# Overlapping the RMSNorm column sums with the last output-projection and expert matmuls, and folding the expert residual into the final accumulation

A Trainium2 kernel in raw Bass, reviewed for correctness before it was run.

## The reference

~~~python
import jax, jax.numpy as jnp
from jax import lax
import numpy as np
D_MODEL = 1024
BATCH = 1
SEQ = 512
DEPTH = 2
DEC_BATCH = 1
DEC_SEQ = 32
PAST_LEN = 1024
CHUNK = 64
N_EVEN = (DEPTH + 1) // 2
N_ODD = DEPTH // 2
D_A = D_MODEL // 2
D_B = D_MODEL // 2
CONV_A_WIDTH = 31
POOL_WINDOWS = (2, 4, 8, 16)
N_POOL_GROUPS = len(POOL_WINDOWS)
D_POOL_GROUP = D_B // N_POOL_GROUPS
POOL_BUF = max(POOL_WINDOWS) - 1
D_IN_EVEN = 2 * D_A + D_B
D_C = D_MODEL
CONV_C_WIDTH = 3
PEER_HEADS = 8
PEER_NKEYS = 128
PEER_EXPERTS = PEER_NKEYS * PEER_NKEYS
PEER_TOPK = 16
PEER_DQ = 256
PEER_DHALF = PEER_DQ // 2
PEER_BLOCK = 128
N_MOD = 6
EPS = 1e-6
kernel_name = 'hybrid_conv_pool_peer_stream_step'
def rmsnorm(x, g):
    xf = x.astype(jnp.float32)
    y = xf * lax.rsqrt(jnp.mean(xf * xf, axis=-1, keepdims=True) + EPS)
    return (y * g.astype(jnp.float32)).astype(x.dtype)
def layernorm(x, g, b):
    xf = x.astype(jnp.float32)
    mu = jnp.mean(xf, axis=-1, keepdims=True)
    var = jnp.mean(jnp.square(xf - mu), axis=-1, keepdims=True)
    y = (xf - mu) * lax.rsqrt(var + EPS)
    return (y * g.astype(jnp.float32) + b.astype(jnp.float32)).astype(x.dtype)
def depthwise_causal_conv(ext, w):
    c = ext.shape[-1]
    return lax.conv_general_dilated(ext, w[:, None, :].astype(ext.dtype), window_strides=(1,),
                                    padding='VALID', dimension_numbers=('NWC', 'WIO', 'NWC'),
                                    feature_group_count=c)
def multiscale_pool(ext, pos0, t):
    p = POOL_BUF
    xf = ext.astype(jnp.float32)
    cs = jnp.concatenate([jnp.zeros_like(xf[:, :1]), jnp.cumsum(xf, axis=1)], axis=1)
    pos = pos0 + jnp.arange(t)
    outs = []
    for gi, w in enumerate(POOL_WINDOWS):
        sl = slice(gi * D_POOL_GROUP, (gi + 1) * D_POOL_GROUP)
        s = cs[:, p + 1:p + 1 + t, sl] - cs[:, p + 1 - w:p + 1 - w + t, sl]
        cnt = jnp.minimum(w, pos + 1).astype(jnp.float32)
        outs.append(s / cnt[None, :, None])
    return jnp.concatenate(outs, axis=-1).astype(ext.dtype)
def mix_even(h, prev_a, prev_b, pos0, w_in, dw_a, db_a, ln_g, ln_b, w_pool, pool_scale, w_out):
    bsz, t, _ = h.shape
    p = h @ w_in
    a_lin, a_gate, b_in = p[..., :D_A], p[..., D_A:2 * D_A], p[..., 2 * D_A:]
    a = a_lin * jax.nn.sigmoid(a_gate)
    ext_a = jnp.concatenate([prev_a, a], axis=1)
    a_conv = depthwise_causal_conv(ext_a, dw_a) + db_a
    a_out = jax.nn.silu(layernorm(a_conv, ln_g, ln_b))
    ext_b = jnp.concatenate([prev_b, b_in], axis=1)
    pooled = (multiscale_pool(ext_b, pos0, t) - b_in).reshape(bsz, t, N_POOL_GROUPS, D_POOL_GROUP)
    b_out = jnp.einsum('btgc,gcd->btgd', pooled, w_pool).reshape(bsz, t, D_B) * pool_scale
    y = jnp.concatenate([a_out, b_out], axis=-1) @ w_out
    return y, ext_a[:, -(CONV_A_WIDTH - 1):], ext_b[:, -POOL_BUF:]
def mix_odd(h, prev_c, w_in, dw_c, w_out):
    p = h @ w_in
    bg, cg, xt = p[..., :D_C], p[..., D_C:2 * D_C], p[..., 2 * D_C:]
    ext = jnp.concatenate([prev_c, cg * xt], axis=1)
    y = (bg * depthwise_causal_conv(ext, dw_c)) @ w_out
    return y, ext[:, -(CONV_C_WIDTH - 1):]
def peer(h, wq, k1, k2, u, v):
    bsz, t, d = h.shape
    m = bsz * t
    pad = (-m) % PEER_BLOCK
    blocks = jnp.pad(h.reshape(m, d), ((0, pad), (0, 0))).reshape(-1, PEER_BLOCK, d)
    def block_fn(hb):
        q = (hb @ wq).reshape(PEER_BLOCK, PEER_HEADS, PEER_DQ)
        s1 = jnp.einsum('phd,hkd->phk', q[..., :PEER_DHALF], k1)
        s2 = jnp.einsum('phd,hkd->phk', q[..., PEER_DHALF:], k2)
        v1, i1 = lax.top_k(s1, PEER_TOPK)
        v2, i2 = lax.top_k(s2, PEER_TOPK)
        cand = (v1[..., :, None] + v2[..., None, :]).reshape(PEER_BLOCK, PEER_HEADS, PEER_TOPK * PEER_TOPK)
        cidx = (i1[..., :, None] * PEER_NKEYS + i2[..., None, :]).reshape(PEER_BLOCK, PEER_HEADS, PEER_TOPK * PEER_TOPK)
        sc, sel = lax.top_k(cand, PEER_TOPK)
        eidx = jnp.take_along_axis(cidx, sel, axis=-1)
        g = jax.nn.softmax(sc.astype(jnp.float32), axis=-1).astype(hb.dtype)
        act = jax.nn.gelu(jnp.einsum('phkd,pd->phk', u[eidx], hb))
        return jnp.einsum('phk,phkd->pd', g * act, v[eidx])
    out = lax.map(block_fn, blocks).reshape(-1, d)[:m]
    return out.reshape(bsz, t, d)
def run_trunk(x, c, prev_a, prev_b, prev_c, pos0, norm_mix_g, norm_ffn_g, w_ada, b_ada,
              w_in_even, dw_a, db_a, ln_a_g, ln_a_b, w_pool, pool_scale, w_out_even,
              w_in_odd, dw_c, w_out_odd, peer_wq, peer_k1, peer_k2, peer_u, peer_v, final_g):
    new_a, new_b, new_c = [], [], []
    c_act = jax.nn.silu(c)
    for l in range(DEPTH):
        mod = c_act @ w_ada[l] + b_ada[l]
        sh1, sc1, g1, sh2, sc2, g2 = [mm[:, None, :] for mm in jnp.split(mod, N_MOD, axis=-1)]
        h = rmsnorm(x, norm_mix_g[l]) * (1 + sc1) + sh1
        i = l // 2
        if l % 2 == 0:
            y, sa, sb = mix_even(h, prev_a[i], prev_b[i], pos0, w_in_even[i], dw_a[i], db_a[i],
                                 ln_a_g[i], ln_a_b[i], w_pool[i], pool_scale[i], w_out_even[i])
            new_a.append(sa)
            new_b.append(sb)
        else:
            y, scc = mix_odd(h, prev_c[i], w_in_odd[i], dw_c[i], w_out_odd[i])
            new_c.append(scc)
        x = x + g1 * y
        h = rmsnorm(x, norm_ffn_g[l]) * (1 + sc2) + sh2
        x = x + g2 * peer(h, peer_wq[l], peer_k1[l], peer_k2[l], peer_u[l], peer_v[l])
    return rmsnorm(x, final_g), jnp.stack(new_a), jnp.stack(new_b), jnp.stack(new_c)
def setup_inputs(seed: int = 0) -> dict:
    key = jax.random.key(seed)
    ks = jax.random.split(key, 32)
    f32 = jnp.float32
    def nrm(k, shape, scale):
        return jax.random.normal(k, shape, f32) * scale
    return {
        'x_prompt': nrm(ks[0], (BATCH, SEQ, D_MODEL), 1.0),
        'x_sample': nrm(ks[1], (DEC_BATCH, DEC_SEQ, D_MODEL), 1.0),
        'state_conv_a': nrm(ks[2], (N_EVEN, DEC_BATCH, CONV_A_WIDTH - 1, D_A), 0.5),
        'state_pool_b': nrm(ks[3], (N_EVEN, DEC_BATCH, POOL_BUF, D_B), 0.5),
        'state_conv_c': nrm(ks[4], (N_ODD, DEC_BATCH, CONV_C_WIDTH - 1, D_C), 0.5),
        'c_prompt': nrm(ks[5], (BATCH, D_MODEL), 1.0),
        'c_sample': nrm(ks[6], (DEC_BATCH, D_MODEL), 1.0),
        'norm_mix_g': 1.0 + nrm(ks[7], (DEPTH, D_MODEL), 0.05),
        'norm_ffn_g': 1.0 + nrm(ks[8], (DEPTH, D_MODEL), 0.05),
        'w_ada': nrm(ks[9], (DEPTH, D_MODEL, N_MOD * D_MODEL), 0.5 * D_MODEL ** -0.5),
        'b_ada': nrm(ks[10], (DEPTH, N_MOD * D_MODEL), 0.02),
        'w_in_even': nrm(ks[11], (N_EVEN, D_MODEL, D_IN_EVEN), D_MODEL ** -0.5),
        'dw_a': nrm(ks[12], (N_EVEN, CONV_A_WIDTH, D_A), CONV_A_WIDTH ** -0.5),
        'db_a': nrm(ks[13], (N_EVEN, D_A), 0.02),
        'ln_a_g': 1.0 + nrm(ks[14], (N_EVEN, D_A), 0.05),
        'ln_a_b': nrm(ks[15], (N_EVEN, D_A), 0.02),
        'w_pool': nrm(ks[16], (N_EVEN, N_POOL_GROUPS, D_POOL_GROUP, D_POOL_GROUP), D_POOL_GROUP ** -0.5),
        'pool_scale': 1.0 + nrm(ks[17], (N_EVEN, D_B), 0.1),
        'w_out_even': nrm(ks[18], (N_EVEN, D_A + D_B, D_MODEL), (D_A + D_B) ** -0.5),
        'w_in_odd': nrm(ks[19], (N_ODD, D_MODEL, 3 * D_C), D_MODEL ** -0.5),
        'dw_c': nrm(ks[20], (N_ODD, CONV_C_WIDTH, D_C), CONV_C_WIDTH ** -0.5),
        'w_out_odd': nrm(ks[21], (N_ODD, D_C, D_MODEL), D_C ** -0.5),
        'peer_wq': nrm(ks[22], (DEPTH, D_MODEL, PEER_HEADS * PEER_DQ), D_MODEL ** -0.5),
        'peer_k1': nrm(ks[23], (DEPTH, PEER_HEADS, PEER_NKEYS, PEER_DHALF), PEER_DHALF ** -0.5),
        'peer_k2': nrm(ks[24], (DEPTH, PEER_HEADS, PEER_NKEYS, PEER_DHALF), PEER_DHALF ** -0.5),
        'peer_u': nrm(ks[25], (DEPTH, PEER_EXPERTS, D_MODEL), D_MODEL ** -0.5),
        'peer_v': nrm(ks[26], (DEPTH, PEER_EXPERTS, D_MODEL), PEER_HEADS ** -0.5),
        'final_g': 1.0 + nrm(ks[27], (D_MODEL,), 0.05),
    }
def reference(x_prompt, x_sample, state_conv_a, state_pool_b, state_conv_c, c_prompt, c_sample,
              norm_mix_g, norm_ffn_g, w_ada, b_ada, w_in_even, dw_a, db_a, ln_a_g, ln_a_b,
              w_pool, pool_scale, w_out_even, w_in_odd, dw_c, w_out_odd,
              peer_wq, peer_k1, peer_k2, peer_u, peer_v, final_g):
    bp = x_prompt.shape[0]
    dt = x_prompt.dtype
    zero_a = jnp.zeros((N_EVEN, bp, CONV_A_WIDTH - 1, D_A), dt)
    zero_b = jnp.zeros((N_EVEN, bp, POOL_BUF, D_B), dt)
    zero_c = jnp.zeros((N_ODD, bp, CONV_C_WIDTH - 1, D_C), dt)
    y_prompt, pa_a, pa_b, pa_c = run_trunk(
        x_prompt, c_prompt, zero_a, zero_b, zero_c, 0, norm_mix_g, norm_ffn_g, w_ada, b_ada,
        w_in_even, dw_a, db_a, ln_a_g, ln_a_b, w_pool, pool_scale, w_out_even,
        w_in_odd, dw_c, w_out_odd, peer_wq, peer_k1, peer_k2, peer_u, peer_v, final_g)
    y_sample, sa_a, sa_b, sa_c = run_trunk(
        x_sample, c_sample, state_conv_a, state_pool_b, state_conv_c, PAST_LEN, norm_mix_g, norm_ffn_g,
        w_ada, b_ada, w_in_even, dw_a, db_a, ln_a_g, ln_a_b, w_pool, pool_scale, w_out_even,
        w_in_odd, dw_c, w_out_odd, peer_wq, peer_k1, peer_k2, peer_u, peer_v, final_g)
    return (y_prompt, y_sample, pa_a, pa_b, pa_c, sa_a, sa_b, sa_c)
_drawn_inputs = setup_inputs
def setup_inputs(seed=0):
    import zlib
    import numpy as np
    out = dict(_drawn_inputs(seed))
    spreads = {}
    factors = {'state_pool_b': 4.306,
     'db_a': 6.307,
     'ln_a_g': 4.324,
     'ln_a_b': 7.647,
     'norm_ffn_g': 3.044}
    for name, (base, spread) in spreads.items():
        noise = np.random.default_rng([zlib.crc32(name.encode()), seed]).standard_normal(out[name].shape)
        drawn = base * np.exp(spread * noise) if base else spread * noise
        out[name] = __import__('jax').numpy.asarray(drawn.astype(out[name].dtype))
    for name, factor in factors.items():
        out[name] = (out[name] * factor).astype(out[name].dtype)
    return out
~~~

## The kernel before

This version passed the check below.

Parts that the change does not touch are left out, as marked.

~~~python
from contextlib import ExitStack, contextmanager
import numpy as np
import concourse.bass as bass
from concourse import mybir
ALU = mybir.AluOpType
ACT = mybir.ActivationFunctionType
AX = mybir.AxisListType
F32 = mybir.dt.float32
F16 = mybir.dt.float16
U32 = mybir.dt.uint32
P = 128
D = 1024
KD = D // P
LAYERS = 2
NP_, NS_ = 512, 32
T = NP_ + NS_
HALF = T // 2
DA = 512
KA = DA // P
WA, WC = 31, 3
WINDOWS = (2, 4, 8, 16)
PB = max(WINDOWS) - 1
HEADS, NKEYS, TOPK = 8, 128, 16
NQ = 2 * HEADS
EPS = 1e-6
NEG = float(np.float32(-3.0e38))
SLOT = 4096
RING = 4
PAIRS = 4
U_SCALE, W_SCALE = 32.0, 16.0
GROUPS = NKEYS // 4
BODIES = GROUPS // 2
AHEAD = GROUPS
SUB = 8
BATCH = 2 * SUB
QBUF = 4
SAMPLE = 4
ROUTE = (SAMPLE, 0, 1, 2, 3)
SPAN = {SAMPLE: 4, 0: 7, 1: 7, 2: 6, 3: 6}
TILE_BATCHES = {t: (NS_ if t == SAMPLE else P) // BATCH for t in ROUTE}
NBATCH = sum(TILE_BATCHES.values())
ADA_SLOTS, IN_SLOTS, OUT_SLOTS, Q_SLOTS = 12, (3, 6), 2, 4
BEFORE = ((5, 4), (5 + GROUPS + 6, 4 + GROUPS + 6))
EARLY = 4
LEAD = (0, 1, 2, 4, 5)
BETWEEN = (3, 6, 7, 8, 9, 10, 11)
FREE_FROM, LAST_FREE = 9, 14
CORNER = max(WINDOWS)
EA_PAD, EB_PAD, EC_PAD = WA - 1, PB, WC - 1
EA_W, EB_W, EC_W = T + 2 * EA_PAD, T + 2 * EB_PAD, T + 2 * EC_PAD
VECTORS = [("norm_mix_g", LAYERS * KD), ("norm_ffn_g", LAYERS * KD), ("b_ada", LAYERS * 6 * KD), ("db_a", KA),
           ("ln_a_g", KA), ("ln_a_b", KA), ("pool_scale", KA), ("final_g", KD), ("dw_a", KA * WA),
           ("dw_c", KD * WC), ("c", KD * 2)]
VEC_AT = {}
VEC_N = 0
for _name, _n in VECTORS:
    VEC_AT[_name] = (VEC_N, _n)
    VEC_N += _n
class Count:
    def __init__(self, n=0):
        self.n, self.turns = n, []
    def at(self, ahead=0):
        value = self.n + ahead
        for turn, per in self.turns:
# ... lines 65 to 71 left out
@contextmanager
def loop(eng, times, *steps):
    with eng.Fori(0, times) as turn:
        starts = [c.n for c, _ in steps]
# ... lines 76 to 82 left out
class Walk:
    def __init__(self):
        self.use, self.act, self.dve = Count(), Count(), Count()
    def take(self, reader, n=1):
        self.use.n += n
        (self.act if reader == "act" else self.dve).n += n
        return self.use.n - 1
    def steps(self, act=0, dve=0):
        return (self.use, act + dve), (self.act, act), (self.dve, dve)
def turn_group(tile):
# ... lines 93 to 119 left out
BLOCK_AT, GATE_AT, TURN_AT, U_USES = _u_phase()
FIRST_BATCH = {}
for _t in ROUTE:
    FIRST_BATCH[_t] = sum(TILE_BATCHES[x] for x in ROUTE[:ROUTE.index(_t)])
TURN_NO = {_t: ROUTE.index(_t) + 1 for _t in ROUTE}
# ... lines 125 to 141 left out
CHUNK_AT = {c: 1 + n for n, c in enumerate(LEAD + BETWEEN)}
POOL_AT = 1 + len(CHUNK_AT)
FIRST_USES = POOL_AT + KA
# ... lines 145 to 167 left out
RESIDUAL, Q_ACT, U_USE, U_ACT = _schedule()
def build(nc, xT, vectors, state_a, state_b, state_c, w_pool, keys, whole_w, split_w, U, V,
          out_y, out_ap, out_as, out_bp, out_bs, out_cp, out_cs, gates_dram, act_dram, x_dram):
    with ExitStack() as ctx:
        def sb(name, shape, dt=F32):
            return ctx.enter_context(nc.sbuf_tensor(name, shape, dt))
        def sem(name):
            return ctx.enter_context(nc.semaphore(name))
        X = sb("X", [P, KD, T])
        H = sb("H", [P, KD, T])
        ACCF = sb("ACC", [P, KD * T])
        ACC = ACCF[:, :].rearrange("p (k t) -> p k t", k=KD)
# ... lines 180 to 213 left out
        EA = part(0, KA, EA_W)
        EB = part(2416, KA, EB_W)
        CONV = part(4712, KA, EB_W)
        YC = part(7008, KA, T)
        SQ = part(9184, KA, T)
        SG = part(11360, 2, T)
        PT = part(12448, 2, KA, EB_W)
        ada_at = [part(7008, SLOT), part(12448, SLOT), ring[:, 1, :], ring[:, 3, :],
                  H[:, :, :].rearrange("p k t -> p (k t)")[:, 0:SLOT], ring[:, 1, :], ring[:, 0, :]]
        BG = part(0, KD, T)
        EC = part(4352, KD, EC_W)
        YO = part(8736, KD, EC_W)
        S = part(0, 4, NQ, NKEYS)
        S5 = part(8192, 4, NKEYS)
        QT = part(8704, QBUF, T)
        ZT = part(8704 + QBUF * T, 4, NKEYS)
# ... lines 230 to 233 left out
        CAND = part(0, HEADS, TOPK * TOPK)
        ZAP = part(2048, HEADS, TOPK * TOPK)
        PICK = part(4096, P, TOPK)
        PLACE = part(6144, 2, P, dt=U32)
        PLF = part(6400, 2, P)
        HOT = arena[:, 8704:14848].bitcast(F16).rearrange("p (s a b n w) -> p s a b n w", s=2, a=3, b=SUB, n=P)
        E2, G1 = HOT[:, :, 0, :, :, :], HOT[:, :, 1:3, :, :, :]
        IT = arena[:, 17024:17152].bitcast(F16).rearrange("p (j t) -> p j t", j=2)
        GS = arena[:, 17152:17280].bitcast(F16).rearrange("p (s t) -> p s t", s=2)
        GT = part(17280, P)
        small = stat[:, :, :].rearrange("p a t -> p (a t)")
        IF = small[:, 0:256].rearrange("p (h j k) -> p h j k", h=HEADS, j=2)
        C8 = small[:, 256:384].rearrange("p (h k) -> p h k", h=HEADS)
        ZS = small[:, 384:392]
        RZ = small[:, 392:400]
        GG = small[:, 400:528].rearrange("p (h k) -> p h k", h=HEADS)
        P8 = small[:, 528:656].bitcast(U32).rearrange("p (h k) -> p h k", h=HEADS)
        KEYS = small[:, 656:912].rearrange("p (j n) -> p j n", j=2)
        stage = ACCF[:, 0:4096].rearrange("p (s g t e) -> p s g t e", s=2, g=BODIES, t=BATCH)
        HM = [a.bitcast(F16).rearrange("p (s k t) -> p s k t", s=2, k=KD) for a in (ACCF[:, :], part(13120, KD * T))]
        H16 = X[:, :, :].rearrange("p k t -> p (k t)").bitcast(F16).rearrange("p (s k t) -> p s k t", s=2, k=KD)
        ahead = H[:, :, :].rearrange("p (a j) t -> p a j t", a=2)
        AB = part(0, 2, 4, T)
        GB = arena[:, 4352:4352 + 2 * T * 8]
        WT = part(13056, 2 * 4 * T).bitcast(F16).rearrange("p (g s j t) -> p g s j t", g=2, s=2, j=4)
        raw = [ring[:, i, :] for i in range(2)]
        parts = [ring[:, 2 + i, :].bitcast(F16).rearrange("p (s n) -> p s n", s=2) for i in range(2)]
        PS = ctx.enter_context(nc.psum_tensor("PS", [P, PAIRS, 1024], F32))
# ... lines 262 to 286 left out
        SEG = ((0, NP_, 0), (NP_, T, 1))
        mod_at = {"sh1": 0, "sc1": 1, "g1": 2, "sh2": 3, "sc2": 4, "g2": 5}
        CONSTS = 5
        NORM = (0, KD + KA, 2 * KD + KA, 3 * KD + KA, 4 * KD + KA)
        PASSES = ((0, 0), (0, 1), (1, 0))
# ... lines 292 to 297 left out
        def _(sp):
# ... lines 299 to 313 left out
            for l in range(LAYERS):
# ... lines 315 to 382 left out
                for m in range(GROUPS - 2, GROUPS):
                    u_turn(m)
                    if m == GROUPS - 2:
                        for s in range(2):
                            sp.wait_ge(g_written[s], 16 * (l + 1) * NBATCH // 2)
                        for k in range(2):
                            if k:
                                sp.wait_ge(g_in, 16 * (l * BODIES + k))
                            sp.dma_start(GB[:, k * T * 8:(k + 1) * T * 8], view[k]).then_inc(g_in, 16)
                        for k in range(2):
                            sp.wait_ge(act_stored[k], 16 * (l * BODIES + 1))
                            sp.dma_start(AB[:, k, :, :].rearrange("p j t -> p (j t)"), act_dram[:, k, :]).then_inc(act_in[k], 16)
                    store_act(m)
                for lane in range(2):
                    sp.wait_ge(act_stored[lane], 16 * (l + 1) * BODIES)
                sp.wait_ge(mm_done, U_USE[l] + U_USES)
                sp.dma_start(X[:, :, :].rearrange("p k t -> p (k t)"), x_dram).then_inc(x_back, 16)
                def next_g(body):
                    sp.wait_ge(w_ready, body * 8 + (l * NKEYS + 10))
                    sp.wait_ge(g_in, body * 16 + 16 * (l * BODIES + 2))
                    if isinstance(body, int):
                        dst, src = GB[:, (body % 2) * T * 8:(body % 2 + 1) * T * 8], view[body + 2]
# ... lines 405 to 426 left out
        def _(pe):
            w, wts, lanes = Walk(), Count(2), (Count(), Count())
            last = [None] * PAIRS
            ada_arrived = [0] * 7
            def begin(reader):
                pair = place(w.use.n)
                if last[pair] is not None:
                    who, value = last[pair]
                    pe.wait_ge(act_read if who == "act" else dve_read, value)
                u = w.take(reader)
                last[pair] = (reader, (w.act if reader == "act" else w.dve).at())
# ... lines 438 to 442 left out
            def from_turn_before(reader):
                count = w.act if reader == "act" else w.dve
                for i in range(PAIRS):
                    last[(w.use.n + i) % PAIRS] = (reader, count.at(i - PAIRS + 1))
            def project(u, lane, m, ks, start, stop, ready=None):
                for k in ks:
                    if ready is not None:
# ... lines 450 to 455 left out
                return mm
            def project_chunk(l, lane, c, ready=None):
                u = begin("act" if c < 16 else "dve")
                m = c % 4
                for k in range(KD):
                    if ready is not None:
                        ready(k)
                    for n, (pw, ph) in enumerate(PASSES):
# ... lines 464 to 468 left out
                        else:
                            for a, b, _ in SEG:
                                mm = pe.matmul(ps(u)[:, a:b], parts[lane][:, pw, k * 512 + m * P:k * 512 + (m + 1) * P],
                                               HM[l][:, ph, k, a:b], start=(k == n == 0), stop=(k == KD - 1 and n == 2))
                mm.then_inc(mm_done, 1)
            def split_ready(lane):
                lanes[lane].n += 1
                pe.wait_ge(split[lane], lanes[lane].at())
            def column_sums(u, src, chunks, semaphore, value, gap=0):
                for k in range(chunks):
                    pe.wait_ge(semaphore, value + k)
                    for a, b, s in SEG:
                        mm = pe.matmul(ps(u)[:, a:b], ones[:, :], src[:, k, a + s * gap:b + s * gap],
                                       start=(k == 0), stop=(k == chunks - 1))
                mm.then_inc(mm_done, 1)
            def ada_rows(s):
                b, r = s // 4, s % 4
                i, _ = ada_buffer(s)
                ada_arrived[i] += 1
                if r == 0 and b:
                    pe.wait_ge(rows_read, b)
                pe.wait_ge(ada_in[i], 16 * ada_arrived[i])
                for k in range(KD):
                    at = k % 4 * 32
                    mm = pe.matmul(PS[at:at + 32, PAIRS - 1, 0:512], cact[:, k, 6 - 2 * r:38 - 2 * r],
                                   ada_at[i][:, k * 512:(k + 1) * 512], start=(r == 0 and k < 4), stop=(r == 3 and k >= 4))
                mm.then_inc(rows_done, 1)
            def ada_turn(b):
                if b:
                    pe.wait_ge(turn_read, b)
                pe.wait_ge(rows_read, b + 1)
                for m in range(4):
                    mm = pe.matmul(PS[:, PAIRS - 1, 512 + 8 * m:520 + 8 * m], mod_rows[:, b % 2, m * P:(m + 1) * P], pick_row,
                                   start=True, stop=True)
                mm.then_inc(turn_done, 1)
            def pool_branch(g):
                u = begin("dve")
                for a, b, s in SEG:
                    o = EB_PAD * (1 + s)
                    mm = pe.matmul(ps(u)[:, a:b], wpool[:, g, :], PT[:, g % 2, g, a + o:b + o], start=True, stop=True)
                mm.then_inc(mm_done, 1)
            def queries(l):
                pe.wait_ge(keys_in, 16 * (l + 1))
                for c in range(NQ):
                    lane = c // 4 % 2
                    if c % 4 == 0:
                        lanes[lane].n += 1
                        pe.wait_ge(split[lane], lanes[lane].at())
                    u = begin("act")
                    for k in range(KD):
                        if c == 0:
                            pe.wait_ge(h_split, KD * l + k + 1)
                        for n, (pw, ph) in enumerate(PASSES):
                            for half in range(2):
                                mm = pe.matmul(ps_halves(u)[:, half, :], parts[lane][:, pw, k * 512 + c % 4 * P:k * 512 + (c % 4 + 1) * P],
                                               H16[:, ph, k, half * HALF:(half + 1) * HALF],
                                               start=(k == n == 0), stop=(k == KD - 1 and n == 2))
                    mm.then_inc(mm_done, 1)
                    if c:
                        scores(l, c - 1)
                scores(l, NQ - 1)
            def scores(l, c):
# ... lines 531 to 536 left out
                pe.matmul(PS[at:at + NS_, place(u), 512:512 + P], QT[:, c % QBUF, NP_:T], keyT[:, c, :],
                          start=True, stop=True).then_inc(mm_done, 1)
            def u_block(lane, j):
                u = begin("act")
                for k in range(KD):
                    for n, (pu, ph) in enumerate(PASSES):
                        for half in range(2):
                            mm = pe.matmul(ps_halves(u)[:, half, :], parts[lane][:, pu, k * 512 + j * P:k * 512 + (j + 1) * P],
                                           H16[:, ph, k, half * HALF:(half + 1) * HALF],
                                           start=(k == n == 0), stop=(k == KD - 1 and n == 2))
                mm.then_inc(mm_done, 1)
            def turn_picks(n, sample):
                u = begin("act")
# ... lines 550 to 559 left out
                else:
                    for j in range(2):
                        pe.transpose(ps(u)[:, j * P:(j + 1) * P], KEYS[:, j, :], ident[:, :])
                    mm = pe.transpose(ps(u)[:, 2 * P:3 * P], GG.rearrange("p h k -> p (h k)"), ident[:, :])
                mm.then_inc(mm_done, 1)
            def gate_step(buf, half):
                u = begin("act")
                for i in range(SUB):
                    b, e = 4 * half + i // 2, i % 2
                    for n in range(2):
                        mm = pe.matmul(ps(u, 1024)[:, i * P:(i + 1) * P], E2[:, buf, b, :, e], G1[:, buf, n, b, :, e],
                                       start=(n == 0), stop=(n == 1))
                mm.then_inc(mm_done, 1)
            def v_group(lane, grp):
                pe.wait_ge(split[lane], lanes[lane].at(1))
                for c in range(KD):
                    u = begin("dve")
                    for j in range(4):
                        if c == 0:
                            pe.wait_ge(w_ready, wts.at(j + 1))
                        for n, (pv, pw) in enumerate(PASSES):
                            for half in range(2):
                                mm = pe.matmul(ps_halves(u)[:, half, :], parts[lane][:, pv, j * D + c * P:j * D + (c + 1) * P],
                                               WT[:, grp, pw, j, half * HALF:(half + 1) * HALF],
                                               start=(j == n == 0), stop=(j == 3 and n == 2))
                    mm.then_inc(mm_done, 1)
                wts.n += 4
                lanes[lane].n += 1
            pe.wait_ge(consts_made, CONSTS)
            pe.wait_ge(cact_ready, 3)
            for l in range(LAYERS):
                column_sums(begin("dve"), H, KD, sq_ready, NORM[2 * l] + 1)
                if l == 0:
                    for s in range(EARLY):
                        ada_rows(s)
                    ada_turn(0)
                    split_ready(0)
                    for c in LEAD:
                        if c == 4:
                            split_ready(1)
                        project_chunk(0, c // 4 % 2, c, (lambda k: pe.wait_ge(hm_split, k + 1)) if c == 0 else None)
                    for n, c in enumerate(BETWEEN):
                        ada_rows(EARLY + 2 * n)
                        ada_rows(EARLY + 2 * n + 1)
                        if c == 8:
                            split_ready(0)
# ... lines 606 to 623 left out
                    split_ready(0)
                    pe.wait_ge(dve_read, 1 + KA)
                    project(u0, 0, 0, range(KA, KD), True, False)
                    project(u1, 0, 1, range(KA, KD), True, False)
                    column_sums(u_sum, CONV, KA, conv_ready, 1, EA_PAD)
                    column_sums(u_sq, SQ, KA, sq_ready, KD + 1)
                    u2 = begin("dve")
                    project(u2, 0, 2, range(KA, KD), True, False)
                    u3 = begin("dve")
                    project(u3, 0, 3, range(KA, KD), True, False)
                    for m, u in enumerate((u0, u1, u2, u3)):
                        project(u, 0, m, range(KA), False, True, lambda k: pe.wait_ge(z_ready, k + 1)).then_inc(mm_done, 1)
                    split_ready(1)
                    for m in range(4):
                        project(begin("dve"), 1, m, range(KD), True, True).then_inc(mm_done, 1)
                else:
                    for c in range(4 * IN_SLOTS[1]):
                        if c % 4 == 0:
                            split_ready(c // 4 % 2)
                        project_chunk(1, c // 4 % 2, c, (lambda k: pe.wait_ge(hm_split, KD + k + 1)) if c == 0 else None)
                    for m in range(8):
                        if m % 4 == 0:
                            split_ready(m // 4)
                        project(begin("dve"), m // 4, m % 4, range(KD), True, True,
                                lambda k: pe.wait_ge(z_ready, KA + k + 1)).then_inc(mm_done, 1)
                column_sums(begin("dve"), H, KD, sq_ready, NORM[2 * l + 1] + 1)
                queries(l)
                m = 0
                for tile in ROUTE:
                    for i in range(SPAN[tile]):
                        lane = m % 2
                        pe.wait_ge(split[lane], lanes[lane].at(1))
                        for j in range(4):
                            u_block(lane, j)
                            if j == 0 and i == turn_group(tile):
                                turn_picks(l * len(ROUTE) + TURN_NO[tile], tile == SAMPLE)
                            for s in gate_steps(tile, i, j):
                                if s % 2 == 0:
                                    pe.wait_ge(hot_ready, l * NBATCH + FIRST_BATCH[tile] + s // 2 + 1)
                                gate_step((FIRST_BATCH[tile] + s // 2) % 2, s % 2)
                        lanes[lane].n += 1
                        m += 1
                for m in range(GROUPS - 2, GROUPS):
                    lane = m % 2
                    pe.wait_ge(split[lane], lanes[lane].at(1))
                    for j in range(4):
                        u_block(lane, j)
                    lanes[lane].n += 1
                drained()
                with loop(pe, BODIES, *w.steps(dve=16), (lanes[0], 1), (lanes[1], 1), (wts, 8)):
                    from_turn_before("dve")
                    for grp in range(2):
                        v_group(grp, grp)
                from_turn_before("dve")
            column_sums(begin("dve"), H, KD, sq_ready, NORM[4] + 1)
        @block.scalar
        def _(act):
            w, lanes = Walk(), (Count(), Count())
            def next_use():
                act.wait_ge(mm_done, w.use.at(1))
                return w.take("act")
            def squares(src, dst, chunks, semaphore, value):
                for k in range(chunks):
                    act.wait_ge(semaphore, value + k)
                    act.activation(dst[:, k, :], src[:, k, :], ACT.Square).then_inc(sq_ready, 1)
            def root():
                w.take("dve")
                act.wait_ge(dve_read, w.dve.at())
                act.activation(stat[:, 2, :], stat[:, 0, :], ACT.Abs_reciprocal_sqrt).then_inc(std_ready, 1)
            def modulate(l, which):
                sh = mod_at["sh1" if which == 0 else "sh2"] * KD
                for k in range(KD):
                    act.wait_ge(xn_ready, NORM[2 * l + which] + k + 1)
                    for a, b, s in SEG:
                        ins = act.activation(H[:, k, a:b], H[:, k, a:b], ACT.Identity,
                                             scale=scale[:, l, which, k, s:s + 1], bias=mod[:, l, sh + k, s:s + 1])
                    ins.then_inc(h_ready, 1)
            def high(lane, scale):
                lanes[lane].n += 1
                act.wait_ge(raw_in[lane], lanes[lane].at() * 16)
                act.wait_ge(mm_done, w.use.at())
                act.activation(parts[lane][:, 0, :], raw[lane], ACT.Copy, scale=scale).then_inc(high_made[lane], 1)
            def store_state(dst, src):
                act.dma_start(dst, src).then_inc(state_out, 16)
            act.dma_start(EA[:, :, EA_PAD + NP_:2 * EA_PAD + NP_], state_a).then_inc(state_in, 16)
            act.dma_start(EB[:, :, EB_PAD + NP_:2 * EB_PAD + NP_], state_b).then_inc(state_in, 16)
            act.dma_start(wpool[:, :, :], w_pool).then_inc(pool_in, 16)
            act.wait_ge(vec_in, 16)
# ... lines 712 to 721 left out
            def take_chunk(c):
                u = next_use()
                g = c % 4
                if 4 <= c < 8:
                    if g >= 2:
                        act.wait_ge(glu_ready, g - 1)
                    act.activation(SG[:, g % 2, :].rearrange("p (b c) -> p b c", b=2), ps_halves(u), ACT.Sigmoid,
                                   scale=1.0 / U_SCALE).then_inc(act_read, 1)
                    return
                dst, pad = (EA, EA_PAD) if c < 4 else (EB, EB_PAD)
# ... lines 732 to 735 left out
            def take_pool(g):
                act.wait_ge(mm_done, w.use.at(1))
                u = w.take("dve")
                act.activation(Z16[:, 0, KA + g, :], ps(u), ACT.Identity, scale=vecs("pool_scale")[:, g:g + 1]).then_inc(z_high, 1)
# ... lines 740 to 743 left out
            for l in range(LAYERS):
                if l == 0:
                    act.wait_ge(x_in, 16)
                    for k in range(KD):
                        act.activation(H[:, k, :], X[:, k, :], ACT.Square).then_inc(sq_ready, 1)
                    root()
                    high(0, U_SCALE)
# ... lines 751 to 847 left out
                def gelu(dst):
                    u = next_use()
                    act.activation(dst.rearrange("p (b c) -> p b c", b=2), ps_halves(u), ACT.Gelu_apprx_tanh,
                                   scale=1.0 / U_SCALE).then_inc(act_read, 1)
                def room(m):
                    stored = l * BODIES + m // 2
                    if stored:
                        act.wait_ge(act_stored[m % 2], 16 * stored)
                def take_picks(n):
# ... lines 857 to 859 left out
                    act.activation(GT, ps(u)[:, 2 * P:3 * P], ACT.Copy, scale=W_SCALE).then_inc(act_read, 1)
                def take_gates(n, half):
                    spilled = l * NBATCH // 2 + n // 2
                    if half == 0 and spilled:
# ... lines 864 to 894 left out
                w.take("dve", KD)
            act.wait_ge(x_back, 16 * LAYERS)
            squares(X, H, KD, x_ready, KD + 1)
            root()
        @block.gpsimd
        def _(pool):
            w = Walk()
            steps = 0
            def link(ins):
                nonlocal steps
                steps += 1
                ins.then_inc(pool_step, 1)
                pool.wait_ge(pool_step, steps)
            pool.memset(ones[:, :], 1.0).then_inc(consts_made, 1)
            link(pool.memset(ident[:, :], 0.0))
            pool.affine_select(out=ident[:, :], in_=ident[:, :], compare_op=ALU.not_equal, fill=1.0, base=0,
# ... lines 911 to 913 left out
            pool.iota(pairs[:, :, :], [[1, P], [0, 2]], base=0, channel_multiplier=0,
                      allow_small_or_imprecise_dtypes=True).then_inc(consts_made, 1)
            for g, wnd in enumerate(WINDOWS):
                pool.memset(inv_count[:, g, wnd - 1:CORNER], 1.0 / wnd)
# ... lines 918 to 922 left out
            for l in range(LAYERS):
# ... lines 924 to 927 left out
                else:
                    pool.wait_ge(x_ready, KD)
                    pool.memset(EC[:, :, 0:EC_PAD], 0.0).then_inc(pads_made, 1)
                    pool.dma_start(EC[:, :, EC_PAD + NP_:2 * EC_PAD + NP_], state_c).then_inc(c_in, 16)
                    w.take("act", 2 * KD)
                    w.take("dve", KD)
# ... lines 934 to 939 left out
        def _(dve):
            w, step, lanes, wf = Walk(), Count(), (Count(), Count()), Count()
            carried = [0]
            def next_use():
                dve.wait_ge(mm_done, w.use.at(1))
                return w.take("dve")
            def link(ins):
# ... lines 947 to 954 left out
            def inverse_root(n, width):
                u = next_use()
                dve.tensor_scalar(stat[:, 0, :], ps(u), 1.0 / width, EPS, ALU.mult, ALU.add).then_inc(dve_read, 1)
                dve.wait_ge(std_ready, n)
                link(dve.tensor_tensor(stat[:, 1, :], stat[:, 0, :], stat[:, 2, :], ALU.mult))
                link(dve.tensor_tensor(stat[:, 1, :], stat[:, 1, :], stat[:, 2, :], ALU.mult))
                link(dve.tensor_scalar(stat[:, 1, :], stat[:, 1, :], -0.5, 1.5, ALU.mult, ALU.add))
                link(dve.tensor_tensor(stat[:, 2, :], stat[:, 1, :], stat[:, 2, :], ALU.mult))
            def norm_x(n):
                inverse_root(n, D)
                for k in range(KD):
                    dve.tensor_tensor(H[:, k, :], X[:, k, :], stat[:, 2, :], ALU.mult).then_inc(xn_ready, 1)
            def residual(l, gate, experts):
                for k in range(KD):
                    if experts:
                        pieces = [(ACC[:, k, a:b], a, b, s) for a, b, s in SEG]
                    else:
                        v = ps_halves(next_use())
                        pieces = [(v[:, 0, :], 0, HALF, 0), (v[:, 1, 0:NP_ - HALF], HALF, NP_, 0), (v[:, 1, NP_ - HALF:HALF], NP_, T, 1)]
                    for y, a, b, s in pieces:
                        ins = dve.scalar_tensor_tensor(out=X[:, k, a:b], in0=y, scalar=mod[:, l, mod_at[gate] * KD + k, s:s + 1],
                                                       in1=X[:, k, a:b], op0=ALU.mult, op1=ALU.add)
                    ins.then_inc(x_ready if experts else dve_read, 1)
                    if k == KD // 2 - 1 and not experts:
                        low(0, U_SCALE)
                dve.wait_ge(x_ready if experts else dve_read, KD * (l + 1) if experts else w.dve.at())
            def low(lane, scale):
                lanes[lane].n += 1
                dve.wait_ge(high_made[lane], lanes[lane].at())
                dve.scalar_tensor_tensor(out=parts[lane][:, 1, :], in0=raw[lane], scalar=scale, in1=parts[lane][:, 0, :],
                                         op0=ALU.mult, op1=ALU.subtract).then_inc(split[lane], 1)
            def split_part(src, dst, made, signal_high, signal):
                for k in range(KD):
                    dve.wait_ge(h_ready, made + k + 1)
                    dve.tensor_copy(dst[:, 0, k, :], src[:, k, :]).then_inc(signal_high, 1)
                    dve.wait_ge(signal_high, l * KD + k + 1)
                    dve.tensor_tensor(dst[:, 1, k, :], src[:, k, :], dst[:, 0, k, :], ALU.subtract).then_inc(signal, 1)
            for i in range(2):
                dve.memset(carrier[:, i:i + 1], 0.0).then_inc(w_ready, 1)
            dve.memset(cact[:, :, :], 0.0).then_inc(cact_ready, 1)
            dve.wait_ge(consts_made, CONSTS)
            dve.tensor_reduce(pick_row, ident[:, :].rearrange("p (g r) -> p r g", g=4)[:, 0:8, :], AX.X, ALU.add).then_inc(
                cact_ready, 1)
            dve.wait_ge(vec_in, 16)
# ... lines 999 to 1022 left out
            for l in range(LAYERS):
# ... lines 1024 to 1037 left out
                if l == 0:
# ... lines 1039 to 1106 left out
                    dve.wait_ge(centered, KA)
                    dve.tensor_copy(carrier[:, 3:4], ps(u, 1)).then_inc(dve_read, 1)
                    inverse_root(2, DA)
                    for k in range(KA):
# ... lines 1111 to 1121 left out
                else:
# ... lines 1123 to 1129 left out
                    for c in range(KD):
                        dve.wait_ge(act_read, first + c + 1)
                        u = next_use()
                        for a, b, s in SEG:
                            o = EC_PAD * (1 + s)
                            ins = dve.tensor_tensor(EC[:, c, a + o:b + o], ps(u)[:, a:b], EC[:, c, a + o:b + o], ALU.mult)
                        ins.then_inc(dve_read, 1)
                        dve.wait_ge(dve_read, w.dve.at())
                        dve.wait_ge(pads_made, 1)
                        dve.wait_ge(c_in, 16)
# ... lines 1140 to 1144 left out
                                link(dve.scalar_tensor_tensor(out=YO[:, c, 0:wide], in0=EC[:, c, i:i + wide], scalar=tap,
                                                              in1=YO[:, c, 0:wide], op0=ALU.mult, op1=ALU.add))
                        for a, b, s in SEG:
                            o = EC_PAD * s
                            ins = dve.tensor_tensor(BG[:, c, a:b], YO[:, c, a + o:b + o], BG[:, c, a:b], ALU.mult)
                        ins.then_inc(z_made, 1)
                        if c:
                            z_low(c - 1)
                        if c == 4:
                            low(0, 1.0)
                    z_low(KD - 1)
                    low(1, 1.0)
                residual(l, "g1", False)
                low(1, U_SCALE)
                norm_x((3, 5)[l])
                dve.wait_ge(x_stored, 16 * (l + 1))
                split_part(H, H16, 2 * KD * l + KD, h_high, h_split)
                q_done = w.act.at()
                def find(best, index, scores_of, n):
                    for x in range(n):
                        ins = dve.max(best(x)[:, 0:8], scores_of(x))
                    link(ins)
                    for x in range(n):
                        dve.max_index(index(x)[:, 0:8], best(x)[:, 0:8], scores_of(x))
                        ins = dve.match_replace(ZT[:, x, :], best(x)[:, 0:8], scores_of(x), NEG)
# ... lines 1170 to 1225 left out
                def hot(tile, b):
                    n = FIRST_BATCH[tile] + b
                    if n >= 2:
                        before = [(t, n - 2 - FIRST_BATCH[t]) for t in ROUTE if 0 <= n - 2 - FIRST_BATCH[t] < TILE_BATCHES[t]][0]
                        dve.wait_ge(mm_done, u_base + GATE_AT[before[0], 2 * before[1] + 1] + 1)
                    buf = n % 2
                    def of(values):
# ... lines 1233 to 1271 left out
                def gates_of(body):
                    at = slice((body % 2) * T * 8, (body % 2 + 1) * T * 8) if isinstance(body, int) else \
                        bass.ds((body % 2) * (T * 8), T * 8)
                    return GB[:, at].rearrange("p (t e) -> p t e", e=8)
                def weigh(a, gate, grp, j):
                    wf.n += 1
                    dve.tensor_tensor(a, a, gate, ALU.mult).then_inc(wf_ready, 1)
                    dve.wait_ge(wf_ready, wf.at())
                    dve.tensor_copy(WT[:, grp, 0, j, :], a).then_inc(w_high, 1)
                    dve.wait_ge(w_high, wf.at())
                    dve.tensor_tensor(WT[:, grp, 1, j, :], a, WT[:, grp, 0, j, :], ALU.subtract).then_inc(w_ready, 1)
                def add(c):
                    dve.wait_ge(dve_read, w.dve.at(1 - KD))
                    u = next_use()
                    acc = ACC[:, c, :].rearrange("p (b c) -> p b c", b=2)
                    dve.tensor_tensor(acc, ps_halves(u), acc, ALU.add).then_inc(dve_read, 1)
                def add_and_prepare(body, lane, more=True):
                    done = w.use.at()
                    for c in range(KD):
                        add(c)
                        if more and c == 0:
                            low(lane, 1.0)
                        if not more and l + 1 < LAYERS and c == 2:
                            low(0, U_SCALE)
                        if more and c in (1, 3, 5, 6):
                            j = (1, 3, 5, 6).index(c)
                            if j == 0:
                                dve.wait_ge(act_in[lane], act_turn(body, lane))
                                dve.wait_ge(g_in, (body + (1 - lane)) * 16 + 16 * (l * BODIES + 1))
                                dve.wait_ge(mm_done, done)
                            weigh(AB[:, lane, j, :], gates_of(body + (1 - lane))[:, :, 4 * lane + j], lane, j)
                def act_turn(body, lane):
                    return (body + (2 - lane)) * 16 + 16 * l * BODIES
                dve.wait_ge(act_in[0], 16 * (l * BODIES + 1))
                dve.wait_ge(g_in, 16 * (l * BODIES + 1))
                for j in range(4):
                    weigh(AB[:, 0, j, :], gates_of(0)[:, :, j], 0, j)
                low(0, 1.0)
                dve.wait_ge(acc_zero, l + 1)
                with loop(dve, BODIES - 1, *w.steps(dve=16), (wf, 8), (lanes[0], 1), (lanes[1], 1)) as turn:
                    add_and_prepare(turn, 1)
                    add_and_prepare(turn, 0)
                add_and_prepare(BODIES - 1, 1)
                add_and_prepare(BODIES - 1, 0, False)
                dve.wait_ge(x_back, 16 * (l + 1))
                dve.wait_ge(dve_read, w.dve.at())
                residual(l, "g2", True)
            inverse_root(6, D)
            for k in range(KD):
                dve.scalar_tensor_tensor(out=H[:, k, :], in0=X[:, k, :], scalar=vecs("final_g")[:, k:k + 1],
                                         in1=stat[:, 2, :], op0=ALU.mult, op1=ALU.mult).then_inc(y_ready, 1)
def kernel(**inputs):
    import concourse.bacc as _bacc
    from concourse.bass_utils import run_bass_kernel_spmd as _run
    x = {k: np.asarray(v) for k, v in inputs.items()}
    def chunks(a):
        n, f = a.shape
        return np.ascontiguousarray(a.T.reshape(f // P, P, n).transpose(1, 0, 2))
    def slots(wt):
# ... lines 1331 to 1369 left out
    args = [nc.dram_tensor(k, v.shape, F32, kind="ExternalInput").ap() for k, v in arrays.items()]
    args += [nc.dram_tensor(k, shape, F32, kind="ExternalOutput").ap() for k, shape in outs.items()]
    scratch = {"gates_dram": (P, BODIES, T, 8), "act_dram": (P, AHEAD, 4 * T), "x_dram": (P, KD * T)}
    args += [nc.dram_tensor(k, shape, F32, kind="Internal").ap() for k, shape in scratch.items()]
# ... lines 1374 to 1382 left out
~~~

## The change

The change shortens the serial gap before each norm. The tensor engine takes the sum's PSUM pair early and accumulates the first five chunks of squares between the last two output matmuls. It adds the other three chunks after them. The last expert body is peeled out of the loop, and the vector engine updates X chunk by chunk while it is still adding expert results, so the squares arrive in time. The sums are issued as two 272-column halves instead of 512 plus 32.

~~~diff
--- before.py
+++ after.py
@@ -44,8 +44,9 @@
 EARLY = 4
 LEAD = (0, 1, 2, 4, 5)
 BETWEEN = (3, 6, 7, 8, 9, 10, 11)
 FREE_FROM, LAST_FREE = 9, 14
+EARLY_SUMS = 5
 CORNER = max(WINDOWS)
 EA_PAD, EB_PAD, EC_PAD = WA - 1, PB, WC - 1
 EA_W, EB_W, EC_W = T + 2 * EA_PAD, T + 2 * EB_PAD, T + 2 * EC_PAD
 VECTORS = [("norm_mix_g", LAYERS * KD), ("norm_ffn_g", LAYERS * KD), ("b_ada", LAYERS * 6 * KD), ("db_a", KA),
@@ -480,8 +481,22 @@
                     for a, b, s in SEG:
                         mm = pe.matmul(ps(u)[:, a:b], ones[:, :], src[:, k, a + s * gap:b + s * gap],
                                        start=(k == 0), stop=(k == chunks - 1))
                 mm.then_inc(mm_done, 1)
+            def norm_sums(u, norm, ks):
+                for k in ks:
+                    pe.wait_ge(sq_ready, NORM[norm] + 1 + k)
+                    for half in range(2):
+                        mm = pe.matmul(ps_halves(u)[:, half, :], ones[:, :], H[:, k, half * HALF:(half + 1) * HALF],
+                                       start=(k == 0), stop=(k == KD - 1))
+                if ks[-1] == KD - 1:
+                    mm.then_inc(mm_done, 1)
+            def output_tail(norm):
+                u6, u7, us = (begin("dve") for _ in range(3))
+                project(u6, 1, 2, range(KD), True, True).then_inc(mm_done, 1)
+                norm_sums(us, norm, range(EARLY_SUMS))
+                project(u7, 1, 3, range(KD), True, True).then_inc(mm_done, 1)
+                norm_sums(us, norm, range(EARLY_SUMS, KD))
             def ada_rows(s):
                 b, r = s // 4, s % 4
                 i, _ = ada_buffer(s)
                 ada_arrived[i] += 1
@@ -569,12 +584,18 @@
                     for n in range(2):
                         mm = pe.matmul(ps(u, 1024)[:, i * P:(i + 1) * P], E2[:, buf, b, :, e], G1[:, buf, n, b, :, e],
                                        start=(n == 0), stop=(n == 1))
                 mm.then_inc(mm_done, 1)
-            def v_group(lane, grp):
+            def v_group(lane, grp, norm=None):
                 pe.wait_ge(split[lane], lanes[lane].at(1))
                 for c in range(KD):
-                    u = begin("dve")
+                    if norm is None or c < 6:
+                        u = begin("dve")
+                    elif c == 6:
+                        u, u7, us = (begin("dve") for _ in range(3))
+                    else:
+                        norm_sums(us, norm, range(EARLY_SUMS))
+                        u = u7
                     for j in range(4):
                         if c == 0:
                             pe.wait_ge(w_ready, wts.at(j + 1))
                         for n, (pv, pw) in enumerate(PASSES):
@@ -582,15 +603,17 @@
                                 mm = pe.matmul(ps_halves(u)[:, half, :], parts[lane][:, pv, j * D + c * P:j * D + (c + 1) * P],
                                                WT[:, grp, pw, j, half * HALF:(half + 1) * HALF],
                                                start=(j == n == 0), stop=(j == 3 and n == 2))
                     mm.then_inc(mm_done, 1)
+                if norm is not None:
+                    norm_sums(us, norm, range(EARLY_SUMS, KD))
                 wts.n += 4
                 lanes[lane].n += 1
             pe.wait_ge(consts_made, CONSTS)
             pe.wait_ge(cact_ready, 3)
             for l in range(LAYERS):
-                column_sums(begin("dve"), H, KD, sq_ready, NORM[2 * l] + 1)
                 if l == 0:
+                    column_sums(begin("dve"), H, KD, sq_ready, NORM[0] + 1)
                     for s in range(EARLY):
                         ada_rows(s)
                     ada_turn(0)
                     split_ready(0)
@@ -633,21 +656,21 @@
                     project(u3, 0, 3, range(KA, KD), True, False)
                     for m, u in enumerate((u0, u1, u2, u3)):
                         project(u, 0, m, range(KA), False, True, lambda k: pe.wait_ge(z_ready, k + 1)).then_inc(mm_done, 1)
                     split_ready(1)
-                    for m in range(4):
+                    for m in range(2):
                         project(begin("dve"), 1, m, range(KD), True, True).then_inc(mm_done, 1)
                 else:
                     for c in range(4 * IN_SLOTS[1]):
                         if c % 4 == 0:
                             split_ready(c // 4 % 2)
                         project_chunk(1, c // 4 % 2, c, (lambda k: pe.wait_ge(hm_split, KD + k + 1)) if c == 0 else None)
-                    for m in range(8):
+                    for m in range(6):
                         if m % 4 == 0:
                             split_ready(m // 4)
                         project(begin("dve"), m // 4, m % 4, range(KD), True, True,
                                 lambda k: pe.wait_ge(z_ready, KA + k + 1)).then_inc(mm_done, 1)
-                column_sums(begin("dve"), H, KD, sq_ready, NORM[2 * l + 1] + 1)
+                output_tail(2 * l + 1)
                 queries(l)
                 m = 0
                 for tile in ROUTE:
                     for i in range(SPAN[tile]):
@@ -669,14 +692,15 @@
                     for j in range(4):
                         u_block(lane, j)
                     lanes[lane].n += 1
                 drained()
-                with loop(pe, BODIES, *w.steps(dve=16), (lanes[0], 1), (lanes[1], 1), (wts, 8)):
+                with loop(pe, BODIES - 1, *w.steps(dve=16), (lanes[0], 1), (lanes[1], 1), (wts, 8)):
                     from_turn_before("dve")
                     for grp in range(2):
                         v_group(grp, grp)
                 from_turn_before("dve")
-            column_sums(begin("dve"), H, KD, sq_ready, NORM[4] + 1)
+                v_group(0, 0)
+                v_group(1, 1, 2 * l + 2)
         @block.scalar
         def _(act):
             w, lanes = Walk(), (Count(), Count())
             def next_use():
@@ -963,22 +987,19 @@
             def norm_x(n):
                 inverse_root(n, D)
                 for k in range(KD):
                     dve.tensor_tensor(H[:, k, :], X[:, k, :], stat[:, 2, :], ALU.mult).then_inc(xn_ready, 1)
-            def residual(l, gate, experts):
+            def residual(l):
                 for k in range(KD):
-                    if experts:
-                        pieces = [(ACC[:, k, a:b], a, b, s) for a, b, s in SEG]
-                    else:
-                        v = ps_halves(next_use())
-                        pieces = [(v[:, 0, :], 0, HALF, 0), (v[:, 1, 0:NP_ - HALF], HALF, NP_, 0), (v[:, 1, NP_ - HALF:HALF], NP_, T, 1)]
+                    v = ps_halves(next_use())
+                    pieces = ((v[:, 0, :], 0, HALF, 0), (v[:, 1, 0:NP_ - HALF], HALF, NP_, 0), (v[:, 1, NP_ - HALF:HALF], NP_, T, 1))
                     for y, a, b, s in pieces:
-                        ins = dve.scalar_tensor_tensor(out=X[:, k, a:b], in0=y, scalar=mod[:, l, mod_at[gate] * KD + k, s:s + 1],
+                        ins = dve.scalar_tensor_tensor(out=X[:, k, a:b], in0=y, scalar=mod[:, l, mod_at["g1"] * KD + k, s:s + 1],
                                                        in1=X[:, k, a:b], op0=ALU.mult, op1=ALU.add)
-                    ins.then_inc(x_ready if experts else dve_read, 1)
-                    if k == KD // 2 - 1 and not experts:
+                    ins.then_inc(dve_read, 1)
+                    if k == KD // 2 - 1:
                         low(0, U_SCALE)
-                dve.wait_ge(x_ready if experts else dve_read, KD * (l + 1) if experts else w.dve.at())
+                dve.wait_ge(dve_read, w.dve.at())
             def low(lane, scale):
                 lanes[lane].n += 1
                 dve.wait_ge(high_made[lane], lanes[lane].at())
                 dve.scalar_tensor_tensor(out=parts[lane][:, 1, :], in0=raw[lane], scalar=scale, in1=parts[lane][:, 0, :],
@@ -1153,9 +1174,9 @@
                         if c == 4:
                             low(0, 1.0)
                     z_low(KD - 1)
                     low(1, 1.0)
-                residual(l, "g1", False)
+                residual(l)
                 low(1, U_SCALE)
                 norm_x((3, 5)[l])
                 dve.wait_ge(x_stored, 16 * (l + 1))
                 split_part(H, H16, 2 * KD * l + KD, h_high, h_split)
@@ -1284,16 +1305,28 @@
                     dve.wait_ge(dve_read, w.dve.at(1 - KD))
                     u = next_use()
                     acc = ACC[:, c, :].rearrange("p (b c) -> p b c", b=2)
                     dve.tensor_tensor(acc, ps_halves(u), acc, ALU.add).then_inc(dve_read, 1)
+                def experts(k, ahead):
+                    dve.wait_ge(dve_read, w.dve.at(ahead))
+                    for a, b, s in SEG:
+                        ins = dve.scalar_tensor_tensor(out=X[:, k, a:b], in0=ACC[:, k, a:b],
+                                                       scalar=mod[:, l, mod_at["g2"] * KD + k, s:s + 1],
+                                                       in1=X[:, k, a:b], op0=ALU.mult, op1=ALU.add)
+                    ins.then_inc(x_ready, 1)
                 def add_and_prepare(body, lane, more=True):
                     done = w.use.at()
                     for c in range(KD):
                         add(c)
                         if more and c == 0:
                             low(lane, 1.0)
-                        if not more and l + 1 < LAYERS and c == 2:
-                            low(0, U_SCALE)
+                        if not more:
+                            if c == 0:
+                                dve.wait_ge(x_back, 16 * (l + 1))
+                            else:
+                                experts(c - 1, -1)
+                            if l + 1 < LAYERS and c == 2:
+                                low(0, U_SCALE)
                         if more and c in (1, 3, 5, 6):
                             j = (1, 3, 5, 6).index(c)
                             if j == 0:
                                 dve.wait_ge(act_in[lane], act_turn(body, lane))
@@ -1312,11 +1345,10 @@
                     add_and_prepare(turn, 1)
                     add_and_prepare(turn, 0)
                 add_and_prepare(BODIES - 1, 1)
                 add_and_prepare(BODIES - 1, 0, False)
-                dve.wait_ge(x_back, 16 * (l + 1))
-                dve.wait_ge(dve_read, w.dve.at())
-                residual(l, "g2", True)
+                experts(KD - 1, 0)
+                dve.wait_ge(x_ready, KD * (l + 1))
             inverse_root(6, D)
             for k in range(KD):
                 dve.scalar_tensor_tensor(out=H[:, k, :], in0=X[:, k, :], scalar=vecs("final_g")[:, k:k + 1],
                                          in1=stat[:, 2, :], op0=ALU.mult, op1=ALU.mult).then_inc(y_ready, 1)
~~~

## The check

The check is the build for the chip, then a run in the instruction-level simulator with its race detector on. The run must end, and the outputs must be finite and agree with the reference within bounds. The ways it can end:

A. it passes
B. a data race: two accesses to the same memory (SBUF, PSUM or DRAM) that nothing orders, a PSUM bank conflict among them
C. a semaphore race: a wait that different increments can meet, or an increment or clear that is not ordered with a wait and can change what the wait sees
D. deadlock or hang: instructions wait on each other for ever, whether the build finds the cycle, the simulator stops, or the run times out
E. NaN or inf turns up in an output or on the way
F. wrong values: finite, but they differ from the reference by more than the check allows
G. a read of memory that was never written or still holds another tile's data, or an access out of bounds
H. the build refuses the kernel: no space, an operand or instruction that the hardware rules do not allow, or a check of the builder such as low-precision accumulation
I. the chip stops the program with an error

## The review, before the run

**Use order and mm_done.** `output_tail` begins u6, u7, us in that order. It increments `mm_done` after u6, after u7, and after the sums (`if ks[-1] == KD - 1`). That is the old numbering, so the other engines' walks still match. `v_group` with `norm` set does the same for c=6, c=7 and us. NORM indices 1, 2, 3, 4 are each used once, and NORM[0] stays in `column_sums`. Safe.

**PSUM slots.** us reuses the pair of the use four earlier (m4, or c=4). `begin` waits for that read, which does not depend on u6. Each half has its own bank and its own `start=(k == 0)`, and the interleaved matmuls go to other pairs. Safe.

**Peeled loop.** The PE loop runs BODIES-1 = 15 turns. `from_turn_before` then restores `last`, and the two explicit `v_group` calls advance `wts` by 8 and each lane by 1. Totals are unchanged.

**Early sums.** The early sums need squares 0..4.
- In the mix phase these need only m0..m4.
- In the expert phase `experts(4, -1)` runs after `add(5)`, and c=6 is issued before the wait. `at(-1)` covers the add of c-1.
- `x_ready` still rises by 8 per layer, and `x_back` is awaited before X is touched.

Safe on the DVE side.

**ACT order.** If `high(1, U_SCALE)` stood before `squares`, it would wait for the last projection's `mm_done` while PE waited for `sq_ready`. Those lines are not shown. `squares` waits chunk by chunk, which would be pointless behind such a `high`, so squares first is likely. Some deadlock risk remains.

**PSUM layout of the sum: the least trusted place.** `norm_sums` writes `ps_halves(u)[:, half, :]`. The reader is unchanged: `dve.tensor_scalar(stat[:, 0, :], ps(u), 1.0 / width, EPS, ...)`.
- `ps(u)` is contiguous: `column_sums` and `pool_branch` fill it as 0:512 and 512:544.
- `ps_halves` cannot be the same columns. A second half at 272..543 would cross column 512, and the Trainium skill's PSUM page limits one matmul output to one bank. The halves must therefore sit at 0..271 and 512..783. The three-dimensional views in `add` and the old `residual` agree.

So for norms 1 to 4 the reader gets:
- tokens 0..271: correct;
- columns 272..511: whatever an earlier use left there;
- columns 512..543, the sample tokens: sums that belong to tokens 272..303.

The same page says a starting matmul clears the written bits of the bank, not its data, so stale values survive. The columns were filled earlier by ada rows, contiguous input-projection chunks or gate steps, so they should be finite. Semaphores order those writes before the read, so no race is expected.

**Size of the damage.** Gate-step outputs are almost all zeros, because each token picks few experts. ada rows are zero on most partitions, because `cact` is zero-padded. A stale 0 gives 0/1024 + 1e-6 and a scale near 1000 instead of about 1. `Abs_reciprocal_sqrt` keeps the square root itself finite even for negative leftovers.

The values then pass through fp16 splits, whose largest finite value is 65504:
- Layer 0 experts: an activation near 3000, times a gate near 1, times `W_SCALE` 16, is 48000 at about one sigma. The tail overflows `WT`.
- Layer 1: `BG` is a product of three projections of H. With H near 1000 it reaches about 1e9 before its fp16 split.

Once the high part is inf, the low part `a - high` is -inf. The three-pass matmul adds them and makes NaN, which reaches the prompt tokens 272..511 of `y_prompt`. If the leftovers are milder or the cast saturates, the outputs are finite but badly wrong.

**Other checks.** H is free when the squares write it, because `ahead` is stored before the V phase. Operand shapes agree (272 columns on both sides), and no new SBUF is allocated.

Chances: A 4%, B 2%, C 1%, D 10%, E 51%, F 27%, G 3%, H 1%, I 1%.

Forecast: E.

## The result

The version produced NaN or inf.

~~~text
NonfiniteError: X has 1 nonfinite elements, 0.0014361213235294116%
~~~

## The repair

A later version passed the same check. Against the failing version:

~~~diff
--- before.py
+++ after.py
@@ -972,19 +972,23 @@
                 step.n += 1
                 settle(dve_step, step.at())
             def settle(semaphore, value):
                 dve.wait_ge(semaphore, value)
                 if not isinstance(value, int):
                     carried[0] += 1
                     dve.memset(carrier[:, carried[0] % 3:carried[0] % 3 + 1], 0.0)
             def inverse_root(n, width):
                 u = next_use()
-                dve.tensor_scalar(stat[:, 0, :], ps(u), 1.0 / width, EPS, ALU.mult, ALU.add).then_inc(dve_read, 1)
+                if n <= 2:
+                    dst, sums = stat[:, 0, :], ps(u)
+                else:
+                    dst, sums = stat[:, 0, :].rearrange("p (b c) -> p b c", b=2), ps_halves(u)
+                dve.tensor_scalar(dst, sums, 1.0 / width, EPS, ALU.mult, ALU.add).then_inc(dve_read, 1)
                 dve.wait_ge(std_ready, n)
                 link(dve.tensor_tensor(stat[:, 1, :], stat[:, 0, :], stat[:, 2, :], ALU.mult))
                 link(dve.tensor_tensor(stat[:, 1, :], stat[:, 1, :], stat[:, 2, :], ALU.mult))
                 link(dve.tensor_scalar(stat[:, 1, :], stat[:, 1, :], -0.5, 1.5, ALU.mult, ALU.add))
                 link(dve.tensor_tensor(stat[:, 2, :], stat[:, 1, :], stat[:, 2, :], ALU.mult))
             def norm_x(n):
                 inverse_root(n, D)
                 for k in range(KD):
                     dve.tensor_tensor(H[:, k, :], X[:, k, :], stat[:, 2, :], ALU.mult).then_inc(xn_ready, 1)
~~~

## Why

**The fault.** The sums for norms 1 to 4 are written in one PSUM layout and read in another.

- The change moves them from `column_sums` to `norm_sums`, whose output is `ps_halves(u)[:, half, :]`.
- The reader was left alone: `dve.tensor_scalar(stat[:, 0, :], ps(u), 1.0 / width, EPS, ALU.mult, ALU.add)`.

`column_sums` fills `ps(u)[:, a:b]` for columns 0..511 and 512..543, so `ps(u)` is contiguous. The two halves are 272 columns each. A contiguous second half would cross column 512, so it must start in the pair's second bank. The later three-dimensional reads in `add` and `residual` agree with that.

Of 544 token positions the reader therefore gets:

- 0..271: the right sums;
- 272..511: bytes left by an earlier use of that pair;
- 512..543, the sample tokens: the sums of tokens 272..303.

**From stale sums to the message.** The message counts one element as 0.0014361213235294116%, so the access has 69632 = 128 × 544 elements. That is one whole chunk of X.

The float32 updates of X are made in pieces of 272, 240 and 32 columns in `residual`, or 512 and 32 in `experts`. None has that size. If the tool tests what an instruction writes, the write that fits is in `split_part(H, H16, ...)`, where `dst[:, 0, k, :]` is a chunk of `H16`, and `H16` is `X` seen as F16. So the tool most likely names the fp16 high part of H, stored in X's bytes. This is inferred from the size; no instruction is printed.

Overflow there needs a large scale at one token. `stat[:, 0, :]` is stale/1024 + 1e-6, and the scale is its absolute reciprocal root. A stale value near 0 gives about 1000. A negative one is doubled by the correction step, since -0.5 × (-1) + 1.5 = 2. A mean square near 1 would give about 1. Multiplied by X, by `norm_ffn_g` (scaled by 3.044) and by the modulation, one element can pass 65504, the largest finite fp16 value. That the message names X, not `stat` or `H`, fits stale columns that had been written and were finite.

**The repair.** In `inverse_root`, calls with `n <= 2` still read `ps(u)`. They are norm 0 and the layer norm, which still use `column_sums`. All later calls read `ps_halves(u)` into `stat[:, 0, :].rearrange("p (b c) -> p b c", b=2)`. This puts half 0 at tokens 0..271 and half 1 at 272..543. Every column read is then one that `norm_sums` wrote, and in token order. It is a cure: it also corrects the sample tokens, whose wrong sums were finite.

The repair touches nothing else. The peeled expert body, the early sums and `experts` stay as they were and the later version passes, so they are not the cause.

**Not settled.** `split_part` into `H16` runs at n = 3 and n = 5, and the message does not say which tripped. It does not say which earlier use left the bytes either. At n = 3 it cannot be a gate step, because those come after `output_tail` in layer 0.

## On a chip

The wrong read would do harm on a chip too. By the Trainium skill's PSUM page, a starting matmul clears written bits and not data, and bytes it does not write stay readable by the vector engine, so tokens 272..511 would be scaled from stale bytes and the sample tokens from other tokens' sums. Whether it would show as inf or only as wrong values depends on the leftovers and was not run.

## The review in hindsight

The review was right in cause and letter. The deciding step was the geometry: "a second half at 272..543 would cross column 512", set beside the unchanged reader of `ps(u)`.

Its account of where the overflow shows was off. It names "the tail overflows `WT`" and a product in `BG`. It passed over an fp16 conversion that comes before either: `split_part(H, H16, 2 * KD * l + KD, h_high, h_split)` follows `norm_x((3, 5)[l])` after one wait, and `H16` is a view of `X`. H with a scale near 1000 can pass 65504 there, and the message names X.

Its first source for the zeros, "Gate-step outputs are almost all zeros", cannot hold for the first bad norm. In layer 0 `output_tail` precedes every gate step, and its sum lies in the pair of the ada rows, where the projections write only the two halves, so of the uses printed ada rows are what can lie there.

The large share kept for F was fair: one element out of 69632 overflowed, and the sample tokens' wrong sums are finite.

## What to carry to other kernels

When a change gives a producer a new PSUM view, find every reader of that use, including helpers the diff does not touch, and compare the views column by column. Equal element counts prove nothing: 2 × 272 in two banks and 544 in a row hold the same number of elements at different columns. A starting matmul leaves the unwritten columns of its bank with old data, which may be finite, so the fault may surface only later, in a narrow dtype conversion. The count and the percentage in a non-finite message give the number of elements tested, and that together with tensor aliases can point to the access.
